# A change to a kernel

A Trainium2 kernel in Tile. Each change is traced through the code before it is run; then its result is given, and at the end why.

## The inputs

From the reference program:

~~~python
D_MODEL = 1024
BATCH = 1
SEQ = 1024
DEPTH = 2
N_MIXERS = 2
RWKV_HEAD = 64
RWKV_HEADS = D_MODEL // RWKV_HEAD
DECAY_LORA = 64
AAA_LORA = 64
MV_LORA = 32
GATE_LORA = 160
GN_EPS = 64e-5
N_RWKV_BRANCHES = 6
ATT_HEADS = 16
QK_HEAD = 64
V_HEAD = 64
Q_LORA = 256
KV_LORA = 128
IDX_HEADS = 8
IDX_DIM = 64
TOPK_MAX = 256
Q_BLOCK = 128
DSA_IN = Q_LORA + KV_LORA + IDX_DIM + IDX_HEADS
REL_BUCKETS = 32
REL_MAX_DIST = 128
D_FF = 2816
CONV_W = 3
DN_ALPHA = (2 * DEPTH) ** 0.25
DN_BETA = (8 * DEPTH) ** -0.25
LN_EPS = 1e-5
kernel_name = "hybrid_rwkv7_dsa_convffn_deepnorm"
~~~

The reference program's inputs, by name, type and shape:

~~~text
x: float32 [1, 1024, 1024]
ln_g: float32 [2, 2, 1024]
ln_b: float32 [2, 2, 1024]
rwkv_mix: float32 [1, 6, 1024]
rwkv_w_rkv: float32 [1, 3, 1024, 1024]
rwkv_w0: float32 [1, 1024]
rwkv_w1: float32 [1, 1024, 64]
rwkv_w2: float32 [1, 64, 1024]
rwkv_a0: float32 [1, 1024]
rwkv_a1: float32 [1, 1024, 64]
rwkv_a2: float32 [1, 64, 1024]
rwkv_v0: float32 [0, 1024]
rwkv_v1: float32 [0, 1024, 32]
rwkv_v2: float32 [0, 32, 1024]
rwkv_g1: float32 [1, 1024, 160]
rwkv_g2: float32 [1, 160, 1024]
rwkv_k_k: float32 [1, 1024]
rwkv_k_a: float32 [1, 1024]
rwkv_r_k: float32 [1, 16, 64]
rwkv_lnx_g: float32 [1, 1024]
rwkv_lnx_b: float32 [1, 1024]
rwkv_w_o: float32 [1, 1024, 1024]
dsa_w_in: float32 [1, 1024, 456]
dsa_q_norm_g: float32 [1, 256]
dsa_kv_norm_g: float32 [1, 128]
dsa_w_uq: float32 [1, 256, 1024]
dsa_w_uk: float32 [1, 16, 64, 128]
dsa_w_uv: float32 [1, 16, 128, 64]
dsa_w_qidx: float32 [1, 256, 512]
dsa_kidx_g: float32 [1, 64]
dsa_kidx_b: float32 [1, 64]
dsa_w_o: float32 [1, 1024, 1024]
rel_bias: float32 [32, 16]
ffn_w_up: float32 [2, 1024, 5632]
ffn_conv_w: float32 [2, 3, 5632]
ffn_conv_b: float32 [2, 5632]
ffn_w_down: float32 [2, 2816, 1024]
~~~

## The kernel

This version passes the check below. Parts that the changes do not touch are left out, as marked.

~~~python
import math
from contextlib import ExitStack, nullcontext
import concourse.bass as bass
import concourse.tile as tile
from concourse import mybir
F32 = mybir.dt.float32
F32R = mybir.dt.float32r
BF16 = mybir.dt.bfloat16
AF = mybir.ActivationFunctionType
ALU = mybir.AluOpType
AX = mybir.AxisListType
D = 1024
T = 1024
KT = 8
E05 = math.exp(-0.5)
ALPHA = 4.0 ** 0.25
LN_EPS = 1e-5
GN_EPS = 64e-5
F_FF = 2816
NF = F_FF // 128
V_MIX, V_W0, V_A0, V_KK, V_KA, V_RK = 0, 48, 56, 64, 72, 80
V_CW, V_CB = 88, 88 + 2 * 3 * 44
V_END = V_CB + 2 * 44
B_LG, B_LB, B_LN = 0, 1, 2
class Ctx:
    pass
def f32(ap):
    return ap.bitcast(F32)
def split(k, raw, hi, lo, hi_eng="a", lo_eng="p"):
    nc = k.nc
    if hi_eng == "a":
        nc.scalar.copy(hi, raw)
    elif hi_eng == "v":
        nc.vector.tensor_copy(hi, raw)
    else:
        nc.gpsimd.tensor_scalar(hi, raw, 1.0, 0.0, ALU.mult, ALU.add)
    eng = nc.vector if lo_eng == "v" else nc.gpsimd
    eng.tensor_tensor(lo, raw, f32(hi), ALU.subtract)
def mm3(k, ps, lhs, rhs, start, stop):
    mm = k.nc.tensor.matmul
    mm(ps, lhs[0], rhs[0], start=start, stop=False)
    mm(ps, lhs[0], rhs[1], start=False, stop=False)
    mm(ps, lhs[1], rhs[0], start=False, stop=stop)
def rstd_of(k, pool, var, n, eps, scale=1.0, tag="rs"):
    nc = k.nc
    ve = pool.tile([128, n], F32, name="ve", tag=tag + "v", bufs=2)
    nc.vector.tensor_scalar(ve, var, scale, eps, ALU.mult, ALU.add)
    rs = pool.tile([128, n], F32, name="rs", tag=tag + "r", bufs=2)
    nc.gpsimd.tensor_tensor(rs, ve, k.mhalf[:, :n], ALU.pow)
    return rs
def layer_norm_rows(k, pool, res, g, b, out):
    nc = k.nc
    st = pool.tile([128, 2, 6], F32, name="st", tag="lnst", bufs=4)
    for h in range(2):
        nc.vector.bn_stats(st[:, h, :], res[h])
    mv = pool.tile([128, 2], F32, name="mv", tag="lnmv", bufs=4)
    nc.vector.bn_aggr(mv, st.rearrange("p a b -> p (a b)"))
    rs = rstd_of(k, pool, mv[:, 1:2], 1, LN_EPS, tag="ln")
    nm = pool.tile([128, 1], F32, name="nm", tag="lnnm", bufs=4)
# ... lines 60 to 64 left out
def load_rows(k, pool, idx, tag, bufs):
    t = pool.tile([128, D], F32, name=f"row{idx}", tag=tag, bufs=bufs)
    k.nc.sync.dma_start(t, k.bvec[idx : idx + 1, :].to_broadcast([128, D]))
    return t
def wsplit(k, u, ap, n=512, lo_eng="v", raw=None):
    raw = (raw or u)("wr")[:, :n]
    lo, hi = u("wl", F32R)[:, :n], u("wh", F32R)[:, :n]
    k.nc.sync.dma_start(raw, ap)
    split(k, raw, hi, lo, "a", lo_eng)
    return hi, lo
def out_z(k, acc, Z, z, g):
    zt = [z(tt, g) for tt in range(4)]
    for i in range(4):
        pt = acc("zt")
        for tt in range(4):
            k.nc.tensor.transpose(pt[:, tt * 128 : (tt + 1) * 128], zt[tt][:, i * 128 : (i + 1) * 128], k.ident)
        split(k, pt, Z[:, 0, i], Z[:, 1, i], "a", "v")
    return Z
def out_proj(k, pool, u, raw, acc, res_tile, Z, w_ap, src, dst, hf, ln_row, row_tag, row_bufs):
    nc = k.nc
    res = {}
    for ch in range(2):
        a = [acc("wo") for _ in range(4)]
        for kt in range(KT):
# ... lines 89 to 93 left out
        for tt in range(4):
# ... lines 95 to 102 left out
    for tt in range(4):
# ... lines 104 to 108 left out
def rwkv(k, src, dst):
    nc, tc = k.nc, k.tc
    with ExitStack() as es:
        P_ = es.enter_context(tc.tile_pool(name="rw", bufs=1))
        PS = es.enter_context(tc.tile_pool(name="rwps", bufs=1, space=bass.MemoryType.PSUM))
        DR = es.enter_context(tc.tile_pool(name="rwdr", bufs=1, space=bass.MemoryType.DRAM))
        zs = DR.tile([T, D], F32, name="zs")
        gsc = DR.tile([2, 160, 512], F32, name="gsc")
        def u(name, dt=F32):
            return P_.tile([128, 512], dt, name=name, tag="u", bufs=k.NU)
        def t(name, dt=F32):
            return P_.tile([128, 512], dt, name=name, tag="t", bufs=5)
        def w4(name, shape):
            return P_.tile(shape, F32, name=name, tag="w", bufs=1)
        def acc(name):
            return PS.tile([128, 512], F32, name=name, tag="acc", bufs=4)
        def mi(name):
            return PS.tile([128, 512], F32, name=name, tag="mi", bufs=1)
        def ud(name):
            return PS.tile([128, 512], F32, name=name, tag="ud", bufs=1)
        def stp(name):
            return PS.tile([128, 512], F32, name=name, tag="st", bufs=2)
        maskA = P_.tile([128, 128], F32, name="maskA")
        nc.sync.dma_start(maskA, k.c_maskA)
        selB = P_.tile([40, 4, 128], F32R, name="selB")
# ... lines 134 to 136 left out
        bsel = P_.tile([128, 2], F32, name="bsel")
        nc.sync.dma_start(bsel, k.c_bsel)
        smask = P_.tile([128, 512], F32, name="smask")
        nc.vector.memset(smask, 1.0)
        nc.vector.memset(smask.rearrange("p (c i) -> p c i", i=64)[:, :, 0:1], 0.0)
        omka = P_.tile([128, 8], F32, name="omka")
        nc.vector.tensor_scalar(omka, k.vec[:, V_KA : V_KA + 8], -1.0, 1.0, ALU.mult, ALU.add)
        omm = P_.tile([128, 48], F32, name="omm")
        nc.vector.tensor_scalar(omm, k.vec[:, V_MIX : V_MIX + 48], -1.0, 1.0, ALU.mult, ALU.add)
        SB = [P_.tile([128, 4, 2, 64], F32, name=f"S{g}") for g in range(2)]
        for z in SB:
            nc.gpsimd.memset(z, 0.0)
        halo = P_.tile([128, 8], F32, name="halo")
# ... lines 150 to 152 left out
        def load_x(hf):
            xT = P_.tile([128, 8, 513], F32, name="xT", tag="xT", bufs=1)
# ... lines 155 to 172 left out
        def mixed(hf, kt, n, xx=None):
            xT = st[hf]["xT"]
            xm, lo, hi = t("xm"), u("xml", F32R), u("xmh", F32R)
            c = V_MIX + 8 * n + kt
            mix = k.vec[:, c : c + 1]
            if xx is not None:
                nc.vector.scalar_tensor_tensor(xm, xx, mix, xT[:, kt, 1:513], ALU.mult, ALU.add)
            else:
                nc.scalar.activation(xm, xT[:, kt, 1:513], AF.Copy, scale=omm[:, c - V_MIX : c - V_MIX + 1])
                nc.vector.scalar_tensor_tensor(xm, xT[:, kt, 0:512], mix, xm, ALU.mult, ALU.add)
            split(k, xm, hi, lo, "a", "p")
            return hi, lo
        def wtile(ap, n=512, lo_eng="v"):
            return wsplit(k, u, ap, n, lo_eng, raw)
        def raw(name):
            return P_.tile([128, 512], F32, name=name, tag="raw", bufs=3)
        def lora1(hf):
# ... lines 190 to 200 left out
            hw = P_.tile([128, 512], F32R, name="hw", tag="hw", bufs=1)
# ... lines 202 to 205 left out
            ha = P_.tile([128, 512], F32R, name="ha", tag="ha", bufs=1)
# ... lines 207 to 229 left out
        def vproj(hf, g):
            a = proj(hf, 2, g, True)
            v = un[hf, g]["v"] = []
            for tt in range(4):
                v.append(P_.tile([128, 512], F32, name="v", tag="v", bufs=4))
                nc.scalar.copy(v[tt], a[tt])
        def slot(ap, x):
            return ap.rearrange("p (c x i) -> p c x i", x=2, i=64)[:, :, x, :]
        def v2(ap):
            return ap.rearrange("p (c i) -> p c i", i=64)
        def lora2(hf, g):
            h_ = st[hf]
            AR = P_.tile([128, 4, 1024], F32, name="AR", tag="AR", bufs=2)
# ... lines 243 to 254 left out
        def decays(hf, g):
            s = un[hf, g]
            AR, sg = s["AR"], s["sg"]
            BK = P_.tile([128, 4, 1024], F32, name="BK", tag="BK", bufs=1)
            PC = P_.tile([128, 4, 8], F32, name="PC", tag="PC", bufs=2)
# ... lines 260 to 277 left out
        def head_sums(ps, src_, i):
            for tt in range(4):
                nc.tensor.matmul(
                    ps[:, tt, 2 * i : 2 * i + 2], src_[:, tt * 128 : (tt + 1) * 128], bsel, start=True, stop=True
                )
        def kproj(hf, g):
            s = un[hf, g]
            AR, BK = s["AR"], s["BK"]
# ... lines 286 to 299 left out
            rn = P_.tile([128, 4, 8], F32, name="rn", tag="rn", bufs=1)
# ... lines 301 to 305 left out
            rnb = P_.tile([40, 512], F32R, name="rnb", tag="rnb", bufs=1)
# ... lines 307 to 313 left out
        def bonus(hf, g):
            s = un[hf, g]
            AR, BK = s["AR"], s["BK"]
            bon = P_.tile([128, 4, 8], F32, name="bon", tag="bon", bufs=2)
# ... lines 318 to 329 left out
        def rproj(hf, g):
            AR = un[hf, g]["AR"]
            a = proj(hf, 0, g, False)
            for i in range(4):
                nc.scalar.copy(slot(AR[:, i], 1), v2(a[i]))
        def prep(hf, g):
            s = un[hf, g]
            AR, BK = s["AR"], s["BK"]
            s["MA"], s["B"] = [], []
            for c in range(8):
                cs = slice(128 * c, 128 * c + 128)
                if c % 4 == 0:
                    MA = P_.tile([128, 4, 8, 128], F32, name="MA", tag="MA", bufs=2)
# ... lines 343 to 353 left out
                B = P_.tile([128, 4, 128], F32, name="B", tag="B", bufs=8)
# ... lines 355 to 359 left out
        def invert(hf, g):
            s = un[hf, g]
            Ln = [m.rearrange("p c a i -> p (c a) i") for m in s["MA"]]
            Lt = P_.tile([128, 32, 32], F32, name="Lt", tag="Lt", bufs=1)
# ... lines 364 to 369 left out
            tmp = P_.tile([128, 256], F32, name="ltmp")
# ... lines 371 to 381 left out
            for sub in range(2):
                L = Ln[sub]
                TX = w4("TX", [128, 32, 32])
# ... lines 385 to 403 left out
        def uv_fill(hf, g, c):
            s = un[hf, g]
            if c == 0:
                s["UV"] = []
                s["lgb"] = [P_.tile([128, 512], F32, name=n, tag=n, bufs=1) for n in ("lg", "lb")]
# ... lines 409 to 413 left out
            UV = P_.tile([128, 8, 64], F32, name="UV", tag="UV", bufs=2)
# ... lines 415 to 422 left out
        def wkv(hf, g, c):
            s = un[hf, g]
            MA, B, AR = s["MA"][c // 4][:, c % 4], s["B"][c], s["AR"]
            q, tt = c % 2, c // 2
            if q == 0:
                s["y"] = P_.tile([128, 512], F32, name="y", tag="y", bufs=2)
            S = SB[g]
            UV = s["UV"].pop(0) if c else uv_fill(hf, g, 0)
# ... lines 431 to 441 left out
            U0 = P_.tile([128, 8, 64], F32, name="U0", tag="U0", bufs=1)
            nc.scalar.copy(U0[64:], sp[:64])
            ups = PS.tile([128, 8, 64], F32, name="ups", tag="ud", bufs=1)
# ... lines 445 to 447 left out
            dps = PS.tile([128, 4, 64], F32, name="dps", tag="ud", bufs=1)
# ... lines 449 to 470 left out
        def gnorm(hf, g, tt):
# ... lines 472 to 474 left out
            mu = P_.tile([128, 8], F32, name="mu", tag="gnm", bufs=3)
# ... lines 476 to 478 left out
            sq = P_.tile([128, 512], F32, name="ysq", tag="tg", bufs=1)
            nc.scalar.activation(sq, y, AF.Square)
            vs = P_.tile([128, 8], F32, name="vs", tag="gvs", bufs=3)
            nc.vector.tensor_reduce(vs, sq.rearrange("p (a v) -> p a v", v=64), AX.X, ALU.add)
            s["gn"] = y, rstd_of(k, P_, vs, 8, GN_EPS, 1.0 / 64, tag="gn")
        def gnorm_out(hf, g, tt, after):
            s = un[hf, g]
            y, rs = s["gn"]
            y3 = y.rearrange("p (a v) -> p a v", v=64)
            z = s["v"][tt]
            with tc.issue_after(after.ins) if after is not None else nullcontext():
                nc.vector.tensor_tensor(y3, y3, rs[:, :, None].to_broadcast([128, 8, 64]), ALU.mult)
                nc.gpsimd.tensor_tensor(y, y, s["lgb"][0], ALU.mult)
                nc.gpsimd.tensor_tensor(z, z, y, ALU.add)
            row = (hf * 4 + tt) * 128
            nc.sync.dma_start(zs[row : row + 128, 512 * g : 512 * g + 512], z)
        def post(hf):
# ... lines 496 to 500 left out
            for j in range(4):
                nc.sync.dma_start(gr[32 * j : 32 * j + 32], gsc[hf, 128:160])
            nc.scalar.copy(gs, gr)
            nc.vector.tensor_tensor(gs[32:64], gr[32:64], f32(gs[32:64]), ALU.subtract)
            nc.vector.tensor_tensor(gs[96:], gr[96:], f32(gs[96:]), ALU.subtract)
            g2 = {}
            def z(tt, g):
                if g not in g2:
                    g2h, g2l = wtile(k.w_g2[:, g * 512 : (g + 1) * 512])
                    g2r, g2s = raw("g2r"), u("g2s", F32R)
                    nc.sync.dma_start(g2r, k.w_g2s[:, g * 512 : (g + 1) * 512])
                    nc.scalar.copy(g2s, g2r)
                    nc.vector.tensor_tensor(g2s[64:], g2r[64:], f32(g2s[64:]), ALU.subtract)
                    g2[g] = g2h, g2l, g2s
                g2h, g2l, g2s = g2[g]
                zt = u("zt")
                row = (hf * 4 + tt) * 128
                tsl = slice(tt * 128, tt * 128 + 128)
                nc.sync.dma_start(zt, zs[row : row + 128, g * 512 : (g + 1) * 512])
                gp = acc("gp")
                mm3(k, gp, (gh[:, tsl], gl[:, tsl]), (g2h, g2l), True, False)
                nc.tensor.matmul(gp, gs[:, tsl], g2s, start=False, stop=True)
                nc.vector.tensor_tensor(zt, zt, gp, ALU.mult)
                return zt
            def prep_z(g, tag, bufs):
                return out_z(k, acc, P_.tile([128, 2, 4, 512], F32R, name="Z", tag=tag, bufs=bufs), z, g)
            def finish(Z):
                out_proj(
                    k, P_, u, raw, acc, lambda: [u("res"), u("res")], Z, k.w_wo, src, dst, hf, B_LN, ("w", "Lt"), 1
                )
            return prep_z, finish
        units = [(hf, g) for hf in range(2) for g in range(2)]
        order = "x0 l0 r0 d0 k0 v0 b0 a0 x1 l1 r1 i0 d1 w0".split()
        def stage(n, i):
            if not 0 <= i < 4:
# ... lines 536 to 541 left out
            elif n == "w":
                for c in range(8):
                    wkv(*un_, c)
            else:
                {"l": lora2, "r": rproj, "d": decays, "k": kproj, "v": vproj, "b": bonus, "a": prep, "i": invert}[n](*un_)
        done = set()
        for j in range(-1, 5):
            for o in order:
                n, i = o[0], j + int(o[1:])
                if (n, i) not in done and i >= 0:
                    done.add((n, i))
                    stage(n, i)
        z0, finish0 = post(0)
# ... lines 555 to 557 left out
        finish0(Z0)
        Z1.append(z1(1, "BK", 1))
        finish1(Z1)
def load_xT(k, pool, src, xh, xl, tmp, psum, keep=None):
    nc = k.nc
    for tt in range(8):
        xr = tmp(f"xr{tt}")
        nc.sync.dma_start(xr, src[tt * 128 : (tt + 1) * 128, :])
        for g in range(2):
            pt = psum("pt")
            for i in range(4):
                kt = 4 * g + i
                nc.tensor.transpose(pt[:, i * 128 : (i + 1) * 128], xr[:, kt * 128 : (kt + 1) * 128], k.ident)
            pv = pt[:, :512].rearrange("p (a b) -> p a b", a=4)
            sl = (slice(None), slice(4 * g, 4 * g + 4), slice(128 * tt, 128 * tt + 128))
            nc.scalar.copy(xh[sl], pv)
            nc.vector.tensor_tensor(xl[sl], pv, f32(xh[sl]), ALU.subtract)
        if keep is not None:
            keep(tt, xr)
def ffn(k, layer, src, dst):
    nc, tc = k.nc, k.tc
    G = 2
    with ExitStack() as es:
        P_ = es.enter_context(tc.tile_pool(name=f"ff{layer}", bufs=1))
        PS = es.enter_context(tc.tile_pool(name=f"ffps{layer}", bufs=1, space=bass.MemoryType.PSUM))
        def w4(name, tag, bufs, dt=F32):
            return P_.tile([128, 1024], dt, name=name, tag=tag, bufs=bufs)
        xh = P_.tile([128, 8, 1024], F32R, name="xh")
        xl = P_.tile([128, 8, 1024], F32R, name="xl")
        acc = {}
        def keep(tt, xr):
            for ch in range(2):
                acc[tt, ch] = P_.tile([128, 512], F32, name=f"acc{tt}_{ch}")
                nc.vector.tensor_scalar(acc[tt, ch], xr[:, ch * 512 : (ch + 1) * 512], ALPHA, None, ALU.mult)
        load_xT(
            k, P_, src, xh, xl, lambda n: w4(n, "tmp", 4),
            lambda n: PS.tile([128, 512], F32, name=n, tag="dd", bufs=4), keep,
        )
        def up(f):
            wr = w4("wr", "wr", 3)
            nc.sync.dma_start(
                wr.rearrange("p (a b) -> p a b", a=8),
                k.w_up[layer].rearrange("(a p) c -> p a c", p=128)[:, :, f * 128 : (f + 1) * 128],
            )
            wh, wl = w4("wuh", "wu", 4, F32R), w4("wul", "wu", 4, F32R)
            split(k, wr, wh, wl, "a", "p")
            ps = PS.tile([128, 1024], F32, name="ups", tag="uu", bufs=2)
            for hf in range(2):
                ts = slice(512 * hf, 512 * hf + 512)
                for kt in range(KT):
                    cs = slice(128 * kt, 128 * kt + 128)
                    mm3(k, ps[:, ts], (wh[:, cs], wl[:, cs]), (xh[:, kt, ts], xl[:, kt, ts]), kt == 0, kt == KT - 1)
            o = w4("cv", "tmp", 4)
# ... lines 611 to 622 left out
        for f in range(NF):
            wd = w4("wd", "wr", 3)
            nc.sync.dma_start(wd, k.w_down[layer, f * 128 : (f + 1) * 128, :])
            gate = up(f)
            val = up(NF + f)
            nc.scalar.activation(gate, gate, AF.Silu)
            nc.vector.tensor_tensor(val, val, gate, ALU.mult)
            hh, hl = w4("hh", "h", 6, F32R), w4("hl", "h", 6, F32R)
            split(k, val, hh, hl, "a", "v")
            wdh, wdl = w4("wdh", "wd", 6, F32R), w4("wdl", "wd", 6, F32R)
            split(k, wd, wdh, wdl, "a", "p")
            hs.append((hh, hl, wdh, wdl))
            if len(hs) == G:
                for tt in range(8):
                    tsl = slice(128 * tt, 128 * tt + 128)
                    for ch in range(2):
                        cs = slice(512 * ch, 512 * ch + 512)
                        ps = PS.tile([128, 512], F32, name="dd", tag="dd", bufs=4)
                        for i, (a, b, c, d) in enumerate(hs):
                            mm3(k, ps, (a[:, tsl], b[:, tsl]), (c[:, cs], d[:, cs]), i == 0, i == G - 1)
                        nc.vector.tensor_tensor(acc[tt, ch], acc[tt, ch], ps, ALU.add)
                hs = []
        lng = load_rows(k, P_, B_LN + 4 * layer + 2, "tmp", 4)
        lnb = load_rows(k, P_, B_LN + 4 * layer + 3, "tmp", 4)
        for tt in range(8):
            r = [acc[tt, 0], acc[tt, 1]]
            layer_norm_rows(k, P_, r, lng, lnb, r)
            for ch in range(2):
                nc.sync.dma_start(dst[tt * 128 : (tt + 1) * 128, ch * 512 : (ch + 1) * 512], r[ch])
def dsa(k, src, dst):
    nc, tc = k.nc, k.tc
    TOPK = 256
    NEG = -1e30
    with ExitStack() as es:
        P_ = es.enter_context(tc.tile_pool(name="ds", bufs=1))
        PS = es.enter_context(tc.tile_pool(name="dsps", bufs=1, space=bass.MemoryType.PSUM))
        DR = es.enter_context(tc.tile_pool(name="dsdr", bufs=1, space=bass.MemoryType.DRAM))
        zs = DR.tile([T, D], F32, name="zs")
        def u(name, dt=F32):
            return P_.tile([128, 512], dt, name=name, tag="u", bufs=6)
        def tagged(tag, bufs, cols=512):
            return lambda name, dt=F32: P_.tile([128, cols], dt, name=name, tag=tag, bufs=bufs)
        qr, qw, qs_, cm_, ph_, ol_ = tagged("qr", 2), tagged("qw", 4), tagged("qs", 2), tagged("cm", 3, 256), tagged("ph", 3), tagged("ols", 1)
        def w4(name, shape=(128, 1024), dt=F32):
            return P_.tile(list(shape), dt, name=name, tag="tmp", bufs=8)
        def acc(name):
            return PS.tile([128, 512], F32, name=name, tag="l", bufs=4)
        def big(name, shape):
            return P_.tile(list(shape), F32R, name=name, tag="big", bufs=3)
        def small(name, n, dt=F32, bufs=4):
            return P_.tile([128, n], dt, name=name, tag=name, bufs=bufs)
        XTh = P_.tile([128, 4, 1024], F32R, name="XTh")
        XTl = P_.tile([128, 4, 1024], F32R, name="XTl")
        kv = P_.tile([128, 8, 128], F32, name="kv")
        widx = P_.tile([128, 8, 8], F32, name="widx")
        rows = {}
        def x_load(tt):
            rows[tt] = []
            for g in range(2):
                xr = u("xr")
                nc.sync.dma_start(xr, src[tt * 128 : tt * 128 + 128, 512 * g : 512 * g + 512])
                rows[tt].append(xr)
        x_load(0)
        win = []
        for kt in range(KT):
            if kt in (2, 5):
                x_load(kt // 2)
            wt = w4("win", (128, 2, 512), F32R)
            raw = qr("wr")
            nc.sync.dma_start(raw[:, :456], k.w_in[kt * 128 : (kt + 1) * 128, :])
            split(k, raw[:, :456], wt[:, 0, :456], wt[:, 1, :456], "a", "pv"[kt % 2])
            win.append(wt)
        grow = tagged("ph", 3)("grow")
        nc.sync.dma_start(grow, k.dsa_rows[0:1, :].to_broadcast([128, 512]))
        xt, hts = {}, {}
        def x_T(tt):
            if tt % 2 == 0:
                xt[tt // 2] = big("X", (128, 2, 8, 256))
            X = xt[tt // 2]
            for g in range(2):
                pt = acc("pt")
                for i in range(4):
                    nc.tensor.transpose(
                        pt[:, i * 128 : (i + 1) * 128], rows[tt][g][:, i * 128 : (i + 1) * 128], k.ident
                    )
                pv = pt.rearrange("p (a b) -> p a b", a=4)
                sl = (slice(4 * g, 4 * g + 4), slice(128 * (tt % 2), 128 * (tt % 2) + 128))
                nc.scalar.copy(X[:, 0, sl[0], sl[1]], pv)
                nc.vector.tensor_tensor(X[:, 1, sl[0], sl[1]], pv, f32(X[:, 0, sl[0], sl[1]]), ALU.subtract)
        def w_in(t8):
            X = xt[t8 // 2]
            ps = acc("win")
            tsl = slice(128 * (t8 % 2), 128 * (t8 % 2) + 128)
            for kt in range(KT):
                mm3(
                    k, ps[:, :456], (X[:, 0, kt, tsl], X[:, 1, kt, tsl]), (win[kt][:, 0, :456], win[kt][:, 1, :456]),
                    kt == 0, kt == KT - 1,
                )
            va = small("va", 3)
            junk = u("junk")
            nc.scalar.activation(junk[:, :256], ps[:, :256], AF.Square, scale=1.0 / 16, accum_out=va[:, 0:1])
            nc.scalar.activation(
                junk[:, 256:384], ps[:, 256:384], AF.Square, scale=128.0 ** -0.5, accum_out=va[:, 1:2]
            )
            st = small("st", 6)
            nc.vector.bn_stats(st, ps[:, 384:448])
            mv = small("mv", 2)
            nc.vector.bn_aggr(mv, st)
            nc.vector.tensor_scalar(va[:, 0:2], va[:, 0:2], 1e-6, None, ALU.add)
            nc.vector.tensor_scalar(va[:, 2:3], mv[:, 1:2], LN_EPS, None, ALU.add)
            rs = small("rs3", 3)
            nc.gpsimd.tensor_tensor(rs, va, k.mhalf[:, :3], ALU.pow)
            hn = hts[t8] = u("hn")
            nc.vector.scalar_tensor_tensor(hn[:, :256], ps[:, :256], rs[:, 0:1], grow[:, :256], ALU.mult, ALU.mult)
            nc.vector.scalar_tensor_tensor(
                hn[:, 256:384], ps[:, 256:384], rs[:, 1:2], grow[:, 256:384], ALU.mult, ALU.mult
            )
            nc.vector.tensor_scalar(hn[:, 384:448], ps[:, 384:448], mv[:, 0:1], rs[:, 2:3], ALU.subtract, ALU.mult)
            nc.vector.tensor_scalar(widx[:, t8, :], ps[:, 448:456], 8.0 ** -0.5 * 0.125, None, ALU.mult)
            nc.vector.tensor_tensor(hn[:, 384:448], hn[:, 384:448], grow[:, 384:448], ALU.mult)
            nc.vector.tensor_tensor(hn[:, 384:448], hn[:, 384:448], grow[:, 448:512], ALU.add)
            nc.vector.tensor_copy(hn[:, 448:512], hn[:, 384:448])
            return nc.gpsimd.tensor_scalar(kv[:, t8], hn[:, 256:384], 1.0, 0.0, ALU.mult, ALU.add)
        def h_T(t8):
            pt = acc("ht")
            for i in range(4):
                nc.tensor.transpose(pt[:, i * 128 : (i + 1) * 128], hts[t8][:, i * 128 : (i + 1) * 128], k.ident)
            pv = pt.rearrange("p (a b) -> p a b", a=4)
            ksl = slice(128 * t8, 128 * t8 + 128)
            nc.scalar.copy(XTh[:, :, ksl], pv)
            nc.vector.tensor_tensor(XTl[:, :, ksl], pv, f32(XTh[:, :, ksl]), ALU.subtract)
        def w_in_steps(t0):
            for tt in range(t0, t0 + 4):
                if tt + 2 < 8 and tt + 2 not in rows:
                    x_load(tt + 2)
                x_T(tt)
                if tt > t0:
                    last_[0] = w_in(tt - 1)
                if tt > t0 + 1:
                    h_T(tt - 2)
                yield
            w_in(t0 + 3)
            h_T(t0 + 2)
            yield
            h_T(t0 + 3)
        last_ = [None]
        for _ in w_in_steps(0):
            pass
        last = last_[0]
        toep = P_.tile([128, 16, 256], F32, name="toep")
        nc.sync.dma_start(toep, k.toep)
        c31 = P_.tile([128, 16], F32, name="c31")
        nc.sync.dma_start(c31, k.c31[0:1, :].to_broadcast([128, 16]))
        for h in range(0, 16, 2):
            with tc.issue_after(last.ins):
                nc.gpsimd.tensor_tensor(
                    toep[:, h : h + 2], toep[:, h : h + 2], c31[:, h : h + 2, None].to_broadcast([128, 2, 256]),
                    ALU.subtract,
                )
        wuv = P_.tile([128, 16, 64], F32, name="wuv")
        nc.sync.dma_start(wuv, k.w_uv)
        cmask = P_.tile([128, 256], F32, name="cmask")
        nc.gpsimd.memset(cmask, 0.0)
        nc.gpsimd.affine_select(
            cmask[:, 128:], cmask[:, 128:], pattern=[[-1, 128]], compare_op=ALU.is_ge, fill=NEG, base=0,
            channel_multiplier=1,
        )
        wq = []
        for kt in range(2):
            wq.append(wsplit(k, qw, k.w_qidx[kt * 128 : (kt + 1) * 128, :], raw=qr))
        QS = {}
        def qidx(lo, n):
            QS[lo] = big("QS", (128, 8, n))
            for m in range(4):
                cs = slice(128 * m, 128 * m + 128)
                ps = acc("qi")
                for kt in range(2):
                    mm3(
                        k, ps[:, :n], (wq[kt][0][:, cs], wq[kt][1][:, cs]),
                        (XTh[:, kt, lo : lo + n], XTl[:, kt, lo : lo + n]), kt == 0, kt == 1,
                    )
                for j in range(2):
                    q_, pj = QS[lo][:, 2 * m + j], ps[64 * j : 64 * j + 64, :n]
                    nc.scalar.copy(q_[:64], pj)
                    if j:
                        nc.scalar.copy(q_[64:], pj)
                        nc.vector.tensor_tensor(q_[64:], pj, f32(q_[64:]), ALU.subtract)
                    else:
                        nc.vector.tensor_tensor(q_[64:], pj, f32(q_[:64]), ALU.subtract)
        sc = {}
        def indexer(b):
            W = 128 * (b + 1)
            s = P_.tile([128, W], F32, name=f"sc{b}")
            sc[b] = s
            lo = 256 if b < 4 else 512
            qs = slice(128 * b - lo, 128 * b - lo + 128)
            for n0 in range(0, W, 512):
                n1 = min(W, n0 + 512)
                n = n1 - n0
                for h in range(8):
                    ps = acc("si")
                    q_ = QS[lo][:, h, qs]
                    nc.tensor.matmul(ps[:, :n], q_, XTh[:, 3, n0:n1], start=True, stop=False)
                    nc.tensor.matmul(ps[:, :n], q_, XTl[:, 3, n0:n1], start=False, stop=True)
                    r = u("relu")
                    nc.scalar.activation(r[:, :n], ps[:, :n], AF.Relu)
                    if h == 0:
                        nc.vector.tensor_scalar(s[:, n0:n1], r[:, :n], widx[:, b, 0:1], None, ALU.mult)
                    else:
                        nc.vector.scalar_tensor_tensor(
                            s[:, n0:n1], r[:, :n], widx[:, b, h : h + 1], s[:, n0:n1], ALU.mult, ALU.add
                        )
            nc.gpsimd.affine_select(
                s[:, W - 128 :], s[:, W - 128 :], pattern=[[-1, 128]], compare_op=ALU.is_ge, fill=-3e38, base=0,
                channel_multiplier=1,
            )
        I32 = mybir.dt.int32
        def topk(blocks):
            nb = len(blocks)
            tag = f"_{blocks[0]}"
            def tiny(name, dt=F32):
                return P_.tile([128, nb], dt, name=name + tag)
            junk = P_.tile([128, 1024], BF16, name="cj", tag="cj", bufs=1)
            pf, cand, cnt, sel = tiny("pf"), tiny("cand"), tiny("cnt"), tiny("sel", I32)
            need = tiny("need")
            def count(keys, thr, op, out):
                for i, key in enumerate(keys):
                    nc.vector.tensor_scalar(
                        junk[:, : key.shape[1]], key, thr if isinstance(thr, float) else thr[:, i : i + 1], None, op,
                        ALU.add, accum_out=out[:, i : i + 1],
                    )
            full, top = [sc[b] for b in blocks], []
            for i, key in enumerate(full):
                W = key.shape[1]
                top.append(P_.tile([128, 1024], BF16, name="top", tag=f"top{i}", bufs=1)[:, :W])
                nc.scalar.copy(top[i], key.bitcast(BF16).rearrange("p (a b) -> p a b", b=2)[:, :, 1])
            count(top, 0.0, ALU.is_ge, cnt)
            nc.vector.tensor_scalar(sel, cnt, TOPK - 0.5, None, ALU.is_ge)
            nc.vector.tensor_scalar(pf.bitcast(I32), sel, 1.0, None, ALU.subtract)
            nc.vector.tensor_scalar(cand.bitcast(I32), pf.bitcast(I32), 1 << 30, None, ALU.bitwise_xor)
            for bit in range(30, -1, -1):
                count(top if bit >= 16 else full, cand, ALU.is_ge, cnt)
                nc.vector.tensor_scalar(sel, cnt, TOPK - 0.5, float(1 << bit), ALU.is_lt, ALU.mult)
                nc.vector.scalar_tensor_tensor(
                    cand.bitcast(I32), sel, (1 << bit) >> 1, cand.bitcast(I32), ALU.bitwise_xor, ALU.bitwise_xor
                )
                yield
            pf = cand
            count(full, pf, ALU.is_gt, cnt)
            nc.vector.tensor_scalar(need, cnt, -1.0, float(TOPK), ALU.mult, ALU.add)
            for i, b in enumerate(blocks):
                W = sc[b].shape[1]
                eq, cum = w4("eq"), w4("cum")
                nc.vector.tensor_scalar(eq[:, :W], sc[b], pf[:, i : i + 1], None, ALU.is_equal)
                nc.vector.tensor_tensor_scan(cum[:, :W], eq[:, :W], eq[:, :W], 0.0, ALU.add, ALU.max)
                nc.vector.scalar_tensor_tensor(
                    eq[:, :W], cum[:, :W], need[:, i : i + 1], eq[:, :W], ALU.is_le, ALU.mult
                )
                nc.vector.scalar_tensor_tensor(sc[b], sc[b], pf[:, i : i + 1], eq[:, :W], ALU.is_gt, ALU.add)
                nc.vector.tensor_scalar(sc[b], sc[b], 1.0, -NEG, ALU.subtract, ALU.mult)
                yield
        qa = {}
        def qabs(pr, g):
            Q = big("Q", (128, 2, 8, 256))
            qa[pr, g] = Q
            ts = slice(256 * pr, 256 * pr + 256)
            for m2 in (2 * g, 2 * g + 1):
                raw, lo, hi = qr("wr"), qw("wl", F32R), qw("wh", F32R)
                nc.sync.dma_start(
                    raw.rearrange("p (a b) -> p a b", a=2),
                    k.w_uq.rearrange("(a p) c -> p a c", p=128)[:, :, 256 * m2 : 256 * m2 + 256],
                )
                split(k, raw, hi, lo, "a", "p")
                kr, kl, kh = qr("ukr"), qw("ukl", F32R), qw("ukh", F32R)
                nc.sync.dma_start(kr, k.w_uk[:, 512 * m2 : 512 * m2 + 512])
                split(k, kr, kh, kl, "a", "p")
                for mm_ in range(2):
                    m = 2 * m2 + mm_
                    ps = acc("q")
                    for kt in range(2):
                        c0 = 256 * kt + 128 * mm_
                        mm3(
                            k, ps[:, :256], (hi[:, c0 : c0 + 128], lo[:, c0 : c0 + 128]), (XTh[:, kt, ts], XTl[:, kt, ts]),
                            kt == 0, kt == 1,
                        )
                    s = qs_("qs", F32R)
                    nc.scalar.activation(s[:64, :256], ps[:64, :256], AF.Copy, scale=0.125)
                    nc.vector.scalar_tensor_tensor(
                        s[64:, :256], ps[:64, :256], 0.125, f32(s[:64, :256]), ALU.mult, ALU.subtract
                    )
                    nc.scalar.activation(s[64:, 256:], ps[64:, :256], AF.Copy, scale=0.125)
                    nc.scalar.activation(s[:64, 256:], ps[64:, :256], AF.Copy, scale=0.125)
                    nc.vector.scalar_tensor_tensor(
                        s[64:, 256:], ps[64:, :256], 0.125, f32(s[64:, 256:]), ALU.mult, ALU.subtract
                    )
                    pa = acc("qa")
                    for j in range(2):
                        c0 = 128 * (2 * mm_ + j)
                        rs_ = s[:, 256 * j : 256 * j + 256]
                        o = pa[:, 256 * j : 256 * j + 256]
                        nc.tensor.matmul(o, kh[:, c0 : c0 + 128], rs_, start=True, stop=False)
                        nc.tensor.matmul(o, kl[:, c0 : c0 + 128], rs_, start=False, stop=True)
                    pv = pa.rearrange("p (a b) -> p a b", a=2)
                    hl = slice(2 * (m % 4), 2 * (m % 4) + 2)
                    split(k, pv, Q[:, 0, hl, :], Q[:, 1, hl, :], "a", "v")
        live = {}
        def logits(b, g, g4):
            W = 128 * (b + 1)
            near = min(W, 256)
            far = W - near
            Q = qa[b // 2, g]
            qs = slice(128 * (b % 2), 128 * (b % 2) + 128)
            if g4 == 0:
                live[b, g] = [small("sums", 8)]
            sums = live[b, g][0]
            pt = live[b, g, g4] = []
            for h4 in range(4):
                h = 4 * (2 * g + g4) + h4
                p = w4("p")
                mn = small("mn", 4, bufs=8)
                cm = cm_("cm")
                mk = sc[b][:, far:] if b >= 2 else cmask[:, 256 - near :]
                nc.gpsimd.tensor_tensor(cm[:, :near], mk, toep[:, h, 256 - near :], ALU.add)
                segs = []
                for n0 in range(0, W, 512):
                    n1 = min(W, n0 + 512)
                    ps = acc("lg")
                    mm3(
                        k, ps[:, : n1 - n0], (Q[:, 0, h % 8, qs], Q[:, 1, h % 8, qs]), (XTh[:, 2, n0:n1], XTl[:, 2, n0:n1]),
                        True, True,
                    )
                    if n0 < far:
                        e = min(n1, far)
                        segs.append((n0, e, ps[:, : e - n0], sc[b][:, n0:e]))
                    if n1 > far:
                        a = max(n0, far)
                        segs.append((a, n1, ps[:, a - n0 : n1 - n0], cm[:, a - far : n1 - far]))
                for i, (a, e, pv, mv_) in enumerate(segs):
                    nc.vector.tensor_tensor_reduce(
                        p[:, a:e], pv, mv_, -1.0, 3e38 if i == 0 else mn[:, i - 1 : i], ALU.add, ALU.min,
                        mn[:, i : i + 1],
                    )
                n = len(segs)
                nc.scalar.activation(
                    p[:, :W], p[:, :W], AF.Exp, bias=mn[:, n - 1 : n], scale=-1.0, accum_out=sums[:, h % 8 : h % 8 + 1]
                )
                pt.append(p)
        def values(b, g, g4):
            pt = live[b, g, g4]
            if g4 == 0:
                live[b, g].append(PS.tile([128, 512], F32, name="ops", tag="o", bufs=1))
            sums, ops = live[b, g]
            ol = PS.tile([128, 512], F32, name="ol", tag="ol", bufs=1)
            for kt in range(b + 1):
                tp = PS.tile([128, 512], F32, name="tp", tag="tp", bufs=2)
                for h4 in range(4):
                    nc.tensor.transpose(tp[:, 128 * h4 : 128 * h4 + 128], pt[h4][:, 128 * kt : 128 * kt + 128], k.ident)
                ph = ph_("ph")
                nc.scalar.copy(ph, tp)
                nc.tensor.matmul(ol, kv[:, kt], ph, start=kt == 0, stop=kt == b)
            ols = ol_("ols")
            nc.scalar.copy(ols, ol)
            for h4 in range(4):
                c0 = 64 * (4 * g4 + h4)
                nc.tensor.matmul(
                    ops[:, c0 : c0 + 64], ols[:, 128 * h4 : 128 * h4 + 128], wuv[:, 4 * (2 * g + g4) + h4, :], start=True,
                    stop=True,
                )
            if g4 == 1:
                ri = small("ri", 8)
                nc.vector.reciprocal(ri, sums)
                zt = P_.tile([128, 512], F32, name="z", tag="z", bufs=2)
                nc.vector.tensor_tensor(
                    zt.rearrange("p (a v) -> p a v", v=64), ops.rearrange("p (a v) -> p a v", v=64),
                    ri[:, :, None].to_broadcast([128, 8, 64]), ALU.mult,
                )
                nc.sync.dma_start(zs[128 * b : 128 * b + 128, 512 * g : 512 * g + 512], zt)
        def post(hf):
            def z(tt, g):
                zt = u("zt")
                row = (hf * 4 + tt) * 128
                nc.sync.dma_start(zt, zs[row : row + 128, 512 * g : 512 * g + 512])
                return zt
            def res():
                r = w4("res")
                return [r[:, :512], r[:, 512:]]
            Z = [out_z(k, acc, big("Z", (128, 2, 4, 512)), z, g) for g in range(2)]
            out_proj(k, P_, u, None, acc, res, Z, k.w_wo2, src, dst, hf, B_LN + 4, ("tmp", "tmp"), 8)
        units = [(2 * pr + bb, g, g4) for pr in range(4) for g in range(2) for bb in range(2) for g4 in range(2)]
        def attention(u0, u1, n1):
            for n in range(u0, u1):
                if n == 0:
                    qabs(0, 0)
                    yield
                    logits(*units[0])
                if n % 4 == 1 and n // 4 < 7:
                    qabs((n // 4 + 1) // 2, (n // 4 + 1) % 2)
                    yield
                if n + 1 < n1:
                    logits(*units[n + 1])
                    yield
                values(*units[n])
                yield
        def index(*blocks):
            for b in blocks:
                indexer(b)
                yield
        def interleave(main, n, side, m):
            done = 0
            for i, _ in enumerate(main):
                want = min(m, -(-m * (i + 1) // n))
                while done < want and next(side, side) is not side:
                    done += 1
            for _ in side:
                pass
        def chain(*gens):
            for g in gens:
                yield from g
        def once(f, *args):
            f(*args)
            yield
        qidx(256, 256)
        indexer(2)
        indexer(3)
        interleave(
            chain(w_in_steps(4), once(qidx, 512, 512), index(4, 5), attention(0, 7, 8)), 26, topk([2, 3]), 33,
        )
        interleave(chain(attention(7, 8, 9), index(6, 7), attention(8, 15, 16)), 20, topk([4, 5]), 33)
        interleave(attention(15, 23, 24), 18, topk([6, 7]), 33)
        for _ in attention(23, 24, 25):
            pass
        post(0)
        for _ in attention(24, 32, 32):
            pass
        post(1)
_INS = ["x", "w_rkv", "w_l1", "w_w2", "w_a2", "w_g2", "w_g2s", "w_wo", "w_up", "w_down", "w_in", "w_qidx", "w_uq", "w_uk", "w_uv", "w_wo2", "toep", "c31",
        "dsa_rows", "vecs", "bvec", "c_ident", "c_maskA",
        "c_selB", "c_bsel"]
_BUCKET_STARTS = [0, 1, 2, 3, 4, 5, 6, 7, 8, 9, 10, 11, 12, 13, 14, 15, 16, 19, 21, 24, 27, 31, 35, 40, 46, 52, 59, 67,
                  77, 87, 99, 113]
def host_layout(i):
    import numpy as np
    A = lambda n: np.asarray(i[n])
# ... lines 1066 to 1075 left out
    o["w_down"] = A("ffn_w_down")
    o["w_in"] = A("dsa_w_in")[0]
    o["w_qidx"] = A("dsa_w_qidx")[0]
    o["w_uq"] = A("dsa_w_uq")[0]
    uk = A("dsa_w_uk")[0].transpose(1, 0, 2).reshape(64, 2048)
# ... lines 1081 to 1085 left out
    rb = A("rel_bias")
    o["toep"] = rb[bucket].transpose(0, 2, 1)
    o["c31"] = rb[31:32]
    o["dsa_rows"] = np.concatenate(
        [A("dsa_" + n)[0] for n in ("q_norm_g", "kv_norm_g", "kidx_g", "kidx_b")]
# ... lines 1091 to 1105 left out
    o["c_maskA"] = np.tile(np.concatenate([lt, le], 1), (2, 1))
# ... lines 1107 to 1115 left out
def setup(tc, args, es):
# ... lines 1117 to 1121 left out
    C = es.enter_context(tc.tile_pool(name="consts", bufs=1))
    k.ident = C.tile([128, 128], F32, name="ident")
    k.nc.sync.dma_start(k.ident, k.c_ident)
    k.vec = C.tile([128, V_END], F32, name="vec")
    k.nc.sync.dma_start(k.vec, k.vecs)
    k.mhalf = C.tile([128, 16], F32, name="mhalf")
    k.nc.gpsimd.memset(k.mhalf, -0.5)
    return k
def trunk(tc, *args):
    with ExitStack() as es:
        k = setup(tc, args[:-1], es)
        out = args[-1]
        DR = es.enter_context(tc.tile_pool(name="scratch", bufs=1, space=bass.MemoryType.DRAM))
        x1, x2, x3 = (DR.tile([T, D], F32, name=f"x{i}") for i in (1, 2, 3))
        rwkv(k, k.x, x1)
        ffn(k, 0, x1, x2)
        dsa(k, x2, x3)
        ffn(k, 1, x3, out)
def kernel(**inputs):
# ... lines 1141 to 1145 left out
    host = host_layout(inputs)
    nc = _bacc.Bacc("TRN2", target_bir_lowering=False, num_devices=1)
    arrays, args = {}, []
    for name in _INS:
        a = _np.ascontiguousarray(host[name])
        arrays[f"in_{name}_dram"] = a
        args.append(nc.dram_tensor(f"in_{name}_dram", a.shape, _mybir.dt.from_np(a.dtype), kind="ExternalInput").ap())
    args.append(nc.dram_tensor("out_0_dram", (T, D), F32, kind="ExternalOutput").ap())
    with _tile.TileContext(nc) as tc:
        trunk(tc, *args)
    r = _run(nc, [arrays], core_ids=[0])
    return r.results[0]["out_0_dram"].reshape(1, T, D)
~~~

## The check

Each version is built for the chip and then run in the instruction-level simulator with its race detector on. The run must end, and the outputs must be finite and agree with the reference within bounds. A version can fail by a data race, a semaphore race, a deadlock, NaN or inf, wrong values, a read of memory that it has not written, or a refusal by the build. The simulator fills memory that was never written with NaN and refuses most reads of bytes that still belong to an earlier tile. Tile gives a tile its slot at its first write; tiles of one tag take their slots in the order in which the code first writes them, while other ready work may be reordered; a deadlock over slots is found when the kernel is built. The race detector takes semaphore waits and drains, with what follows from them, as order. Queue order serves between TensorE's matmuls and transposes, except in the row-tile case below; on another engine it does not order a compute instruction's write after an earlier compute instruction's read, whatever the distance. It also counts as data races, when nothing orders them, two engines on one PSUM bank and 32-partition quadrant, reads included; two matmuls from different row tiles of one tiling mode into one bank and quadrant; and two Pool instructions in which different Q7 cores both read or both write the same 16 partitions, the cores being counted from each operand's start partition. A wait on an engine's compute instruction covers its earlier compute instructions. Most reads of SBUF or PSUM bytes last written under another tensor's name are refused, padding included.

## Change 1, to the kernel above

~~~diff
--- before.py
+++ after.py
@@ -751,34 +751,41 @@
             ksl = slice(128 * t8, 128 * t8 + 128)
             nc.scalar.copy(XTh[:, :, ksl], pv)
             nc.vector.tensor_tensor(XTl[:, :, ksl], pv, f32(XTh[:, :, ksl]), ALU.subtract)
-        def w_in_steps(t0):
-            for tt in range(t0, t0 + 4):
+        def w_in_steps(first, last):
+            for tt in range(first, last):
                 if tt + 2 < 8 and tt + 2 not in rows:
                     x_load(tt + 2)
-                x_T(tt)
-                if tt > t0:
-                    last_[0] = w_in(tt - 1)
-                if tt > t0 + 1:
+                if tt < 8:
+                    x_T(tt)
+                if 0 <= tt - 1 < 8:
+                    done[0] = w_in(tt - 1)
+                if 0 <= tt - 2 < 8:
                     h_T(tt - 2)
                 yield
-            w_in(t0 + 3)
-            h_T(t0 + 2)
-            yield
-            h_T(t0 + 3)
-        last_ = [None]
-        for _ in w_in_steps(0):
+        done = [None]
+        for _ in w_in_steps(0, 6):
             pass
-        last = last_[0]
-        toep = P_.tile([128, 16, 256], F32, name="toep")
-        nc.sync.dma_start(toep, k.toep)
+        wq_ = P_.tile([128, 4, 512], F32R, name="wq", tag="wq", bufs=1)
+        wq = []
+        for kt in range(2):
+            raw = qr("wr")
+            nc.sync.dma_start(raw, k.w_qidx[kt * 128 : (kt + 1) * 128, :])
+            wq.append((wq_[:, 2 * kt], wq_[:, 2 * kt + 1]))
+            split(k, raw, *wq[kt], "a", "p")
         c31 = P_.tile([128, 16], F32, name="c31")
         nc.sync.dma_start(c31, k.c31[0:1, :].to_broadcast([128, 16]))
-        for h in range(0, 16, 2):
-            with tc.issue_after(last.ins):
-                nc.gpsimd.tensor_tensor(
-                    toep[:, h : h + 2], toep[:, h : h + 2], c31[:, h : h + 2, None].to_broadcast([128, 2, 256]),
-                    ALU.subtract,
-                )
+        toep = []
+        def load_toep(g, after):
+            t_ = P_.tile([128, 8, 256], F32, name="toep", tag="wq" if g else "toep", bufs=1)
+            toep.append(t_)
+            nc.sync.dma_start(t_, k.toep[:, 8 * g : 8 * g + 8])
+            for h in range(0, 8, 2):
+                with tc.issue_after(after.ins):
+                    nc.gpsimd.tensor_tensor(
+                        t_[:, h : h + 2], t_[:, h : h + 2],
+                        c31[:, 8 * g + h : 8 * g + h + 2, None].to_broadcast([128, 2, 256]), ALU.subtract,
+                    )
+        load_toep(0, done[0])
         wuv = P_.tile([128, 16, 64], F32, name="wuv")
         nc.sync.dma_start(wuv, k.w_uv)
         cmask = P_.tile([128, 256], F32, name="cmask")
@@ -787,9 +794,6 @@
             cmask[:, 128:], cmask[:, 128:], pattern=[[-1, 128]], compare_op=ALU.is_ge, fill=NEG, base=0,
             channel_multiplier=1,
         )
-        wq = []
-        for kt in range(2):
-            wq.append(wsplit(k, qw, k.w_qidx[kt * 128 : (kt + 1) * 128, :], raw=qr))
         QS = {}
         def qidx(lo, n):
             QS[lo] = big("QS", (128, 8, n))
@@ -915,16 +919,21 @@
                     nc.vector.scalar_tensor_tensor(
                         s[64:, 256:], ps[64:, :256], 0.125, f32(s[64:, 256:]), ALU.mult, ALU.subtract
                     )
-                    pa = acc("qa")
-                    for j in range(2):
-                        c0 = 128 * (2 * mm_ + j)
-                        rs_ = s[:, 256 * j : 256 * j + 256]
-                        o = pa[:, 256 * j : 256 * j + 256]
-                        nc.tensor.matmul(o, kh[:, c0 : c0 + 128], rs_, start=True, stop=False)
-                        nc.tensor.matmul(o, kl[:, c0 : c0 + 128], rs_, start=False, stop=True)
-                    pv = pa.rearrange("p (a b) -> p a b", a=2)
-                    hl = slice(2 * (m % 4), 2 * (m % 4) + 2)
-                    split(k, pv, Q[:, 0, hl, :], Q[:, 1, hl, :], "a", "v")
+                    if m > 4 * g:
+                        absorb(*ready)
+                    ready = Q, m, s, kh, kl
+            absorb(*ready)
+        def absorb(Q, m, s, kh, kl):
+            pa = acc("qa")
+            for j in range(2):
+                c0 = 128 * (2 * (m % 2) + j)
+                rs_ = s[:, 256 * j : 256 * j + 256]
+                o = pa[:, 256 * j : 256 * j + 256]
+                nc.tensor.matmul(o, kh[:, c0 : c0 + 128], rs_, start=True, stop=False)
+                nc.tensor.matmul(o, kl[:, c0 : c0 + 128], rs_, start=False, stop=True)
+            pv = pa.rearrange("p (a b) -> p a b", a=2)
+            hl = slice(2 * (m % 4), 2 * (m % 4) + 2)
+            split(k, pv, Q[:, 0, hl, :], Q[:, 1, hl, :], "a", "v")
         live = {}
         def logits(b, g, g4):
             W = 128 * (b + 1)
@@ -942,7 +951,7 @@
                 mn = small("mn", 4, bufs=8)
                 cm = cm_("cm")
                 mk = sc[b][:, far:] if b >= 2 else cmask[:, 256 - near :]
-                nc.gpsimd.tensor_tensor(cm[:, :near], mk, toep[:, h, 256 - near :], ALU.add)
+                nc.gpsimd.tensor_tensor(cm[:, :near], mk, toep[g][:, h % 8, 256 - near :], ALU.add)
                 segs = []
                 for n0 in range(0, W, 512):
                     n1 = min(W, n0 + 512)
@@ -973,13 +982,18 @@
                 live[b, g].append(PS.tile([128, 512], F32, name="ops", tag="o", bufs=1))
             sums, ops = live[b, g]
             ol = PS.tile([128, 512], F32, name="ol", tag="ol", bufs=1)
-            for kt in range(b + 1):
-                tp = PS.tile([128, 512], F32, name="tp", tag="tp", bufs=2)
-                for h4 in range(4):
-                    nc.tensor.transpose(tp[:, 128 * h4 : 128 * h4 + 128], pt[h4][:, 128 * kt : 128 * kt + 128], k.ident)
-                ph = ph_("ph")
-                nc.scalar.copy(ph, tp)
-                nc.tensor.matmul(ol, kv[:, kt], ph, start=kt == 0, stop=kt == b)
+            ph = {}
+            for kt in range(b + 2):
+                if kt <= b:
+                    tp = PS.tile([128, 512], F32, name="tp", tag="tp", bufs=2)
+                    for h4 in range(4):
+                        nc.tensor.transpose(
+                            tp[:, 128 * h4 : 128 * h4 + 128], pt[h4][:, 128 * kt : 128 * kt + 128], k.ident
+                        )
+                    ph[kt] = ph_("ph")
+                    nc.scalar.copy(ph[kt], tp)
+                if kt:
+                    nc.tensor.matmul(ol, kv[:, kt - 1], ph[kt - 1], start=kt == 1, stop=kt == b + 1)
             ols = ol_("ols")
             nc.scalar.copy(ols, ol)
             for h4 in range(4):
@@ -1012,8 +1026,6 @@
         def attention(u0, u1, n1):
             for n in range(u0, u1):
                 if n == 0:
-                    qabs(0, 0)
-                    yield
                     logits(*units[0])
                 if n % 4 == 1 and n // 4 < 7:
                     qabs((n // 4 + 1) // 2, (n // 4 + 1) % 2)
@@ -1041,11 +1053,14 @@
         def once(f, *args):
             f(*args)
             yield
+        win_rest = w_in_steps(6, 10)
         qidx(256, 256)
+        next(win_rest)
         indexer(2)
+        next(win_rest)
         indexer(3)
         interleave(
-            chain(w_in_steps(4), once(qidx, 512, 512), index(4, 5), attention(0, 7, 8)), 26, topk([2, 3]), 33,
+            chain(win_rest, once(qabs, 0, 0), once(qidx, 512, 512), once(load_toep, 1, done[0]), index(4, 5), attention(0, 7, 8)), 26, topk([2, 3]), 33,
         )
         interleave(chain(attention(7, 8, 9), index(6, 7), attention(8, 15, 16)), 20, topk([4, 5]), 33)
         interleave(attention(15, 23, 24), 18, topk([6, 7]), 33)
~~~

### Trace

1. Hunks in order.
- `w_in_steps(first, last)`: guards replace the tail; tags `big`, `u`, `l`, `tmp` (the `win` tiles). `done` replaces `last_`.
- Query-index weights move to `wq_` [128, 4, 512], tag `wq`, one slot. `toep` becomes two [128, 8, 256] tiles, tags `toep` and `wq`.
- Old `wsplit` into `qw` is removed.
- `qabs`: the second half becomes `absorb`, one `m` late; tags `qs` (2), `qw` (4), `l` (4).
- `logits`: `toep[g][:, h % 8, ...]`.
- `values`: matmul one `kt` late; tags `tp` (2), `ph` (3), bank `ol`.
- `attention` loses `qabs(0, 0)` and a yield. The driver calls `next(win_rest)` twice and extends the chain.

2. Loop indices. `w_in_steps(0, 6)`: tt=0 does x_T(0); tt=1 x_T(1), w_in(0); tt=2 x_T(2), w_in(1), h_T(0); tt=5 x_T(5), w_in(4), h_T(3). `w_in_steps(6, 10)`: tt=6 x_T(6), w_in(5), h_T(4); tt=7 x_T(7), w_in(6), h_T(5); tt=8 w_in(7), h_T(6); tt=9 h_T(7) only, since `0 <= tt - 1 < 8` is false for 8. Each block is done once. Loads: row 0 comes before the `win` loop, rows 1 and 2 from it and 3 to 7 at tt=1 to 5, so every `rows[tt]` exists before its `x_T`.

3. Are inputs ready for early consumers? `qidx(256, 256)` reads XTh and XTl columns 256 to 511, written by h_T(2) and h_T(3) at tt=4 and 5. `indexer(2)` reads plane 3 up to 384 and `indexer(3)` up to 512, with `widx` rows 2 and 3 from w_in(2) and w_in(3). `qabs(0, 0)` reads columns 0 to 255. `qidx(512, 512)` follows h_T(7) in the chain. All written.

4. `big`, three slots, first writes in order: X0, X1, X2, QS256, X3, Q00, QS512, Q01. QS256 needs X0 gone, last read by w_in(1). X3 (tt=6) takes X1's slot, last read by w_in(3). Q00 takes X2's, last read by w_in(5) at tt=6. QS512 comes after w_in(7) and indexer(3), so X3 and QS256 are both free; it takes one and Q01 the other. At n=5 Q10 needs Q00 free: its last reader is logits of unit 3, issued at n=2. No release depends on a later tile of the tag.

5. `u`, six slots. Entering tt=4: x4 (2), x5 (2), hn2, junk2. x6 takes junk2's slot and then one of x4's after x_T(4), whose transposes need no new `u` tile. The other x4 slot serves junk3; hn3 is first written after both junk activations and can take junk3's slot, or hn2's after h_T(2), which needs only hn2. At tt=5: x5, x6, hn3 hold five; x7 takes the free one and an x5 slot after x_T(5). After the first call x6, x7 and hn4 hold five. After tt=6: x7 and hn5 hold three, so the `relu` tiles of indexer(2) cycle through the other three, each freed by its DVE read. Closed.

6. `tmp`: eight `win` tiles last until w_in(7) at tt=8, the first step of the interleaved chain. Does anything take `tmp` before? `topk` takes `eq` only after 31 yields, and `p` comes with attention; `qabs` takes none. Main yields are now 2+1+1+1+2+16 = 23 against n=26. After 23, want is ceil(33·23/26) = 30, and `for _ in side` drains the remaining three. sc[2] as mask is first used in unit 8, after that interleave. The drained `eq`/`cum` tiles share eight slots with the four `p` tiles of unit 7, so room exists.

7. `wq` slot. `wq_` is 4·512·4 = 8192 bytes, `toep[1]` 8·256·4 = 8192, `toep[0]` 8192; the old `toep` was 16384. The sum is unchanged. `wq_` holds hi at 0 and lo at 1 for kt=0, 2 and 3 for kt=1; `split` unpacks (hi, lo) and `qidx` uses `wq[kt][0]`, `[1]` in that sense. The last reader is qidx(512), and `once(load_toep, 1, ...)` is next in the chain, so the DMA waits on those matmuls, which depend on nothing from it. The DMA writes all bytes of `toep[1]` before Pool reads. Units 4 to 7 are the first with g=1; logits(4) is issued at n=3, later than the load.

8. `once(load_toep, 1, done[0])` evaluates its argument when the chain is built: `done[0]` is then w_in(6)'s kv copy, a real Pool instruction. `load_toep(0, done[0])` gets w_in(4)'s. Neither depends on `toep`, so the NoSync edges make no cycle. `interleave` has its own local `done`, which does not touch the list. h = 8g + 4·g4 + h4, so `h % 8` and `c31[:, 8 * g + h ...]` select the old heads.

9. `qabs` slots. m runs 4g to 4g+3; absorb runs for m-1 when m > 4g, with the last after the loop: four calls. `m % 2` equals the old `mm_`. `qs` has two slots: s(m) and s(m-1) are live, and s(m+1) waits for absorb(m-1), already issued.
`qw` has four: hi1, lo1, kh1, kl1. The second `m2` takes hi1's and lo1's slots after mm3 of 4g+1. kh2 and kl2 need kh1 and kl1, whose last reader absorb(4g+1) now stands later in code, after mm3(4g+2). Could that close a cycle? mm3(4g+2) needs hi2 and lo2, each written on its engine before kh2 or kl2; absorb(4g+1) needs s(4g+1), kh1, kl1 and an `l` bank. Of four banks only ps(4g+2) must remain held; pa(4g) is read out by ACT and DVE instructions preceding kh2 in code. Even in strict code order, PE reaches absorb(4g+1), kh1 is released, and ACT goes on. No cycle.

10. `absorb` is defined after `qabs` but first called after both definitions run. Within a bank, j=0 finishes its pair before j=1 starts. By the Trainium skill's PSUM page a start clears the bits of the bank and not the data, so the finished half survives.

11. `values`: b=0: kt=0 transposes and copies ph[0], kt=1 multiplies with start and stop. b=7: kt=1 starts, kt=8 reads ph[7] and stops. `ph` holds two live tiles of three; `grow` shares the tag but its last read is in w_in(7). `tp` holds two banks, each freed by the copy. Transposes between the `ol` matmuls write other banks, so their flags cannot clear `ol`'s bits. The sum order is unchanged.

12. New operands: Pool reads and writes only SBUF in the `wq_` split and in `load_toep`, on the same partitions. The skill bars Pool from PSUM; neither place touches it. `post` keeps its call: at post(0) two Z tiles and Q30 fill `big`, with QS512 long unused.

13. Weighing. No fault was found. The riskiest new access is kh2/kl2 reusing slots that the delayed `absorb(4g+1)` still reads; it closes because that call needs neither tile and a free `l` bank exists. Second is `toep[1]` over `wq_`, closed by its place after `once(qidx, 512, 512)`. The forecast is that the version should pass.

Verdict before the run: it passes the check (chance of passing: 90 in 100).

### Result

The version passed the check.

## Why change 1 passed

A near version deadlocked:

~~~text
DeadlockException: Deadlock detected!
Tile wr_14166 (needed by I-14169, InstDMACopy from kernel.py::887) is waiting for a slot of tag 'qr' of pool 'ds' (bufs=2); all of that tag's slots are held by ukr_14127, wr_14121.
Tile wh_14123 (needed by I-14125, InstTensorCopy from kernel.py::32) is waiting for a slot of tag 'qw' of pool 'ds' (bufs=4); all of that tag's slots are held by wh_13735, wh_13741, wl_13734, wl_13740.
Tile cm_14527 (needed by I-14528, InstTensorTensor from kernel.py::946) is waiting for a slot of tag 'cm' (without tag= or offset=, a tile's tag is its name) of pool 'ds' (bufs=3); all of that tag's slots are held by cm_14497, cm_14507, cm_14517.
[cut]
~~~

From that version to this one (the hunks that bear on the fault; 2 others are left out):

~~~diff
--- before.py
+++ after.py
@@ -766,14 +766,25 @@
         for _ in w_in_steps(0, 6):
             pass
-        toep = P_.tile([128, 16, 256], F32, name="toep")
-        nc.sync.dma_start(toep, k.toep)
+        wq_ = P_.tile([128, 4, 512], F32R, name="wq", tag="wq", bufs=1)
+        wq = []
+        for kt in range(2):
+            raw = qr("wr")
+            nc.sync.dma_start(raw, k.w_qidx[kt * 128 : (kt + 1) * 128, :])
+            wq.append((wq_[:, 2 * kt], wq_[:, 2 * kt + 1]))
+            split(k, raw, *wq[kt], "a", "p")
         c31 = P_.tile([128, 16], F32, name="c31")
         nc.sync.dma_start(c31, k.c31[0:1, :].to_broadcast([128, 16]))
-        for h in range(0, 16, 2):
-            with tc.issue_after(done[0].ins):
-                nc.gpsimd.tensor_tensor(
-                    toep[:, h : h + 2], toep[:, h : h + 2], c31[:, h : h + 2, None].to_broadcast([128, 2, 256]),
-                    ALU.subtract,
-                )
+        toep = []
+        def load_toep(g, after):
+            t_ = P_.tile([128, 8, 256], F32, name="toep", tag="wq" if g else "toep", bufs=1)
+            toep.append(t_)
+            nc.sync.dma_start(t_, k.toep[:, 8 * g : 8 * g + 8])
+            for h in range(0, 8, 2):
+                with tc.issue_after(after.ins):
+                    nc.gpsimd.tensor_tensor(
+                        t_[:, h : h + 2], t_[:, h : h + 2],
+                        c31[:, 8 * g + h : 8 * g + h + 2, None].to_broadcast([128, 2, 256]), ALU.subtract,
+                    )
+        load_toep(0, done[0])
         wuv = P_.tile([128, 16, 64], F32, name="wuv")
         nc.sync.dma_start(wuv, k.w_uv)
@@ -784,7 +795,4 @@
             channel_multiplier=1,
         )
-        wq = []
-        for kt in range(2):
-            wq.append(wsplit(k, qw, k.w_qidx[kt * 128 : (kt + 1) * 128, :], raw=qr))
         QS = {}
         def qidx(lo, n):
~~~

The change most easily breaks where `once(qabs, 0, 0)` now comes before `once(qidx, 512, 512)` in the chain. `qidx` is the last reader of the query-index weights.

In the near version, `wq.append(wsplit(k, qw, ...))` puts two pairs of weights in tag `qw`, which has four slots. They stay there past `qabs(0, 0)`. The message shows this: `wh_14123` waits for a slot of `qw`, held by `wh_13735`, `wh_13741`, `wl_13734` and `wl_13740`. `wr_14166` waits for `qr`, held by `ukr_14127` and `wr_14121`; the latter is likely the raw tile that the blocked split reads.

The release needs the matmuls of `qidx(512, 512)`, whose `qi` tiles have tag `l` and come after the `q` and `qa` tiles of `qabs(0, 0)`. Those are first written by matmuls that need the blocked `qw` tiles. The rule that tiles of one tag are first written in code order, stated with the check, closes the cycle in `l`. The `l` link is read from the code; the printed part of the message does not show it.

Here `wq_ = P_.tile([128, 4, 512], F32R, name="wq", tag="wq", bufs=1)` holds the weights outside `qw`, so `qabs` starts with four free slots. The half `toep[1]` takes that slot only after `qidx(512, 512)`, and `toep[0]` has its own, so the move costs no space.

On a chip. No chip run of this version is shown, and a pass in the simulator leaves that open.

The trace in hindsight. The forecast was right, but its reasons close the real risk only in part. Step 7 comes nearest: it places `wq_` in its own slot and gives `qidx(512)` as its last reader. Step 9 counts the four `qw` slots only inside `qabs`. It never asks who held them on entry, which is where the near version stops. Step 13 accordingly ranks the `kh2`/`kl2` reuse as riskiest.

Recounted: 23 main yields, 30 side steps, 8192 bytes per tile, and `done[0]` from w_in(6) all stand.

The pass settles the doubts on slots of `u`, `big`, `qs` and `l`. Step 12 leans on `out_proj`, which is partly left out.

To carry over. When a block that allocates from a shared tag is moved ahead of the last reader of tiles in that tag, count the slots held on entry to the block, and check whether that reader's own output tile comes after the block's in another tag.
